# A change to a kernel

A Trainium2 kernel in raw Bass. Each change is traced through the code before it is run; then its result is given, and at the end why.

## The inputs

From the reference program:

~~~python
D_MODEL = 1024
BATCH = 1
SEQ = 256
DEPTH = 2
N_MIXERS = 2
D_FF = 2816
HG_HEADS = 8
HG_KEY = D_MODEL // HG_HEADS
HG_VAL = D_MODEL // HG_HEADS
HG_CHUNK = 64
FOX_HEADS = 16
FOX_HEAD_DIM = D_MODEL // FOX_HEADS
Q_BLOCK = 128
N_HG_LAYERS = (DEPTH + 1) // 2
N_FOX_LAYERS = DEPTH // 2
EPS = 1e-6
MASK_VALUE = -1e30
MIN_GATE = 1e-30
N_MEM = 256
N_MIXERS_2 = 3
HEAD_DIM = 64
MIX_HEADS = 12
MIX_WIDTH = MIX_HEADS * HEAD_DIM
XA_HEADS = 4
XA_WIDTH = XA_HEADS * HEAD_DIM
OUT_IN = MIX_WIDTH + XA_WIDTH
ROPE_THETA = 500000.0
ROT_DIM = HEAD_DIM // 4
LN_EPS = 1e-5
RMS_EPS = 1e-6
DEEPNORM_ALPHA = (2.0 * DEPTH) ** 0.25
DEEPNORM_BETA = (8.0 * DEPTH) ** -0.25
NSA_KV_HEADS = 4
NSA_GROUP = MIX_HEADS // NSA_KV_HEADS
NSA_KV_WIDTH = NSA_KV_HEADS * HEAD_DIM
CMP_LEN = 32
CMP_STRIDE = 16
CMP_HIDDEN = 128
SEL_BLOCK = 64
SEL_TOPK = 16
WINDOW = 512
NSA_QBLOCK = 32
NSA_IN = MIX_WIDTH + 6 * NSA_KV_WIDTH + 3 * MIX_HEADS + XA_WIDTH
MLA_Q_RANK = 256
MLA_KV_RANK = 128
def setup_inputs(seed=0):
    out = dict(first_inputs(seed))
    for name, value in second_inputs(seed + 1).items():
        if name != "x":
            out[name + "_2"] = value
    return out
def setup_inputs(seed=0):
    import zlib
    import numpy as np
    out = dict(_drawn_inputs(seed))
    spreads = {}
    factors = {'fox_q_norm_g': 6.041,
     'fox_k_norm_g': 5.54,
     'nsa_cmp_pe_2': 7.529,
     'mla_q_norm_2': 8.0,
     'mla_kv_norm_2': 8.0,
     'moe_b_grp_2': 8.0,
     'moe_b_exp_2': 8.0}
    for name, (base, spread) in spreads.items():
        noise = np.random.default_rng([zlib.crc32(name.encode()), seed]).standard_normal(out[name].shape)
        drawn = base * np.exp(spread * noise) if base else spread * noise
        out[name] = __import__('jax').numpy.asarray(drawn.astype(out[name].dtype))
    for name, factor in factors.items():
        out[name] = (out[name] * factor).astype(out[name].dtype)
    return out
~~~

## The kernel

This version passes the check below. Parts that the changes do not touch are left out, as marked.

~~~python
from contextlib import ExitStack
import numpy as np
import concourse.bass as bass
from concourse import mybir
F32 = mybir.dt.float32
F32R = mybir.dt.float32r
BF16 = mybir.dt.bfloat16
I32 = mybir.dt.int32
U32 = mybir.dt.uint32
ALU = mybir.AluOpType
ACT = mybir.ActivationFunctionType
X_AXIS = mybir.AxisListType.X
# ... lines 13 to 15 left out
KD = D // P
# ... lines 17 to 31 left out
SLOTS = 3
# ... lines 33 to 56 left out
    for first, half, at in [(0, 8, C_ROTN), (64, 8, C_ROTN), (64, 16, C_ROTM)]:
# ... lines 58 to 88 left out
        self.sem, self.n = sem, 0
# ... lines 90 to 93 left out
    def wait(self, eng, n=None):
        eng.wait_ge(self.sem, self.n if n is None else n)
class Ring:
    def __init__(self, ctx, nc, slots):
        self.slots = slots
        self.full = [ctx.enter_context(nc.semaphore(f"slot_full_{s}")) for s in range(SLOTS)]
# ... lines 100 to 106 left out
    def slot(self, n):
# ... lines 108 to 114 left out
        self.psum = psum
# ... lines 116 to 146 left out
class Core:
    def __init__(self, ctx, nc, a):
# ... lines 149 to 188 left out
        self.psum = ctx.enter_context(nc.psum_tensor("banks", [P, 8, 512], F32))
# ... lines 190 to 198 left out
        self.xs_hi, self.xs_lo = s("xs_hi"), s("xs_lo")
# ... lines 200 to 208 left out
        self.moe = dict((n, s("moe_" + n)) for n in (
            "gu_used", "dn_used", "gu_hi", "dn_hi", "gu_lo", "dn_lo", "silu", "hidden", "turned", "ht_hi", "ht_lo",
            "gathered", "xs_hi", "xs_lo", "y_hi", "y_lo", "scattered", "added", "gate_copied",
# ... lines 212 to 259 left out
class Start:
# ... lines 261 to 268 left out
    def sp(self, eng):
        k, r = self.k, self.k.ring
        r.wait_free(eng, self.fill)
        xt = r.slot(self.fill)[:, 0:TT * D].rearrange("p (t d) -> p t d", t=TT)
# ... lines 273 to 288 left out
        for half in (0, HD):
# ... lines 290 to 299 left out
    def pe(self, pe):
# ... lines 301 to 303 left out
        xt = k.ring.slot(self.fill)
# ... lines 305 to 343 left out
        for kk in range(KD):
# ... lines 345 to 358 left out
        for kk in range(KD):
# ... lines 360 to 364 left out
class Ffn:
# ... lines 366 to 382 left out
    def sp(self, eng):
        k, r, half = self.k, self.k.ring, self.body // 2
        turns = (self.steps // 2) // half
        def load(f, i, more):
            n = self.fills[f]
            r.wait_free(eng, n, more)
            slot, full = r.slot(n), r.full[n % SLOTS]
            wg, wu, wd = self.sources(i, f)
            for at, src in ((0, wg), (1, wu)):
                eng.dma_start(slot[:, at * 2048:(at + 1) * 2048].rearrange("p (k n) -> p k n", k=KD),
                              src).then_inc(full, 16)
            eng.dma_start(slot[:, 4096:6144].rearrange("p (j n) -> p j n", j=2), wd).then_inc(full, 16)
# ... lines 395 to 399 left out
    def act_split(self, act, j, base, more):
        k, n = self.k, self.fills[j // 2]
        b, jj, raw = j % 2, j % 2, k.ring.slot(n)
# ... lines 403 to 410 left out
    def dve_split_gu(self, dve, j, base):
        k, n = self.k, self.fills[j // 2]
        b, jj, raw = j % 2, j % 2, k.ring.slot(n)
# ... lines 414 to 418 left out
    def dve_split_out(self, dve, j, base):
        k, n = self.k, self.fills[j // 2]
        b, jj, raw = j % 2, j % 2, k.ring.slot(n)
# ... lines 422 to 454 left out
    def pe_gate_up(self, pe, b, base, first=False):
# ... lines 456 to 458 left out
        for part in range(2):
            for kk in range(KD):
                if first and part == 0 and kk % 2 == 0:
                    pe.wait_ge(k.xs_lo, 4 * self.split + kk // 2 + 1)
# ... lines 463 to 479 left out
        for kk in range(KD):
# ... lines 481 to 507 left out
    def dve_input(self, dve):
        k = self.k
        for c in range(4):
# ... lines 511 to 514 left out
            ins.then_inc(k.xs_lo, 1)
# ... lines 516 to 602 left out
class Mixer:
# ... lines 604 to 611 left out
    def sp_blocks(self, eng, names=None):
        k, last = self.k, None
        for n, i, src in [self.block_fill[name] for name in names or self.block_fill]:
# ... lines 615 to 618 left out
            eng.dma_start(k.ring.slot(n)[:, i * 2048:i * 2048 + KD * width].rearrange("p (k n) -> p k n", k=KD),
                          src.rearrange("(k p) n -> p k n", p=P)).then_inc(k.ring.full[n % SLOTS], 16)
    def block(self, name):
        n, i, src = self.block_fill[name]
        width = src.shape[1]
        return n, self.k.ring.slot(n)[:, i * 2048:i * 2048 + KD * width].rearrange("p (k n) -> p k n", k=KD)
    def project(self, pe, out, w, moving, start=True):
        for kk in range(KD):
# ... lines 627 to 630 left out
        for kk in range(0, KD, per):
# ... lines 632 to 654 left out
    def pe_wait_input(self, pe):
        pe.wait_ge(self.k.xs_lo, 4 * self.in_split + 4)
# ... lines 657 to 661 left out
    def pe_tile(self, pe, out, made, n, x, split=None):
        for i, m in enumerate(made):
# ... lines 664 to 666 left out
            for j in range(per):
                kk = i * per + j
                if split is not None and kk % 2 == 0:
                    pe.wait_ge(self.k.xs_lo, 4 * split + kk // 2 + 1)
# ... lines 671 to 675 left out
        for made, n, to in self.jobs[name]:
# ... lines 677 to 696 left out
    def act_pieces(self, act, upto):
        k = self.k
        end = self.job_end[upto] if isinstance(upto, str) else upto
        while self.act_at < end:
# ... lines 701 to 706 left out
    def dve_pieces(self, dve, upto):
        k = self.k
        end = self.job_end[upto] if isinstance(upto, str) else upto
        while self.dve_at < end:
# ... lines 711 to 723 left out
    def dve_input(self, dve, src):
        k = self.k
        for c in range(4):
            cs = slice(2 * c, 2 * c + 2)
            dve.wait_ge(k.xs_hi, self.hi0 + c + 1)
            dve.tensor_tensor(k.half[0][:, cs], src[:, cs], k.half[1][:, cs].bitcast(F32), ALU.subtract).then_inc(k.xs_lo, 1)
# ... lines 730 to 743 left out
    def plan_out_pieces(self):
        self.in_pieces = len(self.piece_list)
        for n in range(KD):
            fill = self.out_fills[n // 4]
            w = self.k.ring.slot(fill)[:, 0:4096].rearrange("p (k n) -> p k n", k=KD)
            self.jobs[f"out{n}"] = self.plan_pieces(fill, w, slice((n % 4) * P, (n % 4 + 1) * P), 4)
            self.job_end[f"out{n}"] = len(self.piece_list)
    def sp_out(self, eng):
        k = self.k
        for half, n in enumerate(self.out_fills):
            k.ring.wait_free(eng, n)
            eng.dma_start(k.ring.slot(n)[:, 0:4096].rearrange("p (k n) -> p k n", k=KD),
# ... lines 756 to 761 left out
    def dve_out(self, dve, scale=1.0):
        k = self.k
        self.dve_pieces(dve, self.in_pieces + PIECES)
        for c in range(4):
            cs = slice(2 * c, 2 * c + 2)
            dve.wait_ge(k.xs_hi, self.hi0 + 4 + c + 1)
            dve.tensor_tensor(k.half[1][:, cs], k.cat[:, cs], k.half[0][:, cs].bitcast(F32), ALU.subtract).then_inc(k.xs_lo, 1)
# ... lines 769 to 774 left out
class Hgrn2(Mixer):
    STEPS, PER_STEP = 16, 2
    def __init__(self, k, norm):
# ... lines 778 to 788 left out
        for h, n in enumerate(self.v_fills):
            self.plan_rows([f"hg_v{h}0", f"hg_v{h}1"], n, k.ring.slot(n)[:, 0:4096].rearrange("p (k n) -> p k n", k=KD), 512)
# ... lines 791 to 796 left out
        self.q, self.kk, self.f, self.g = part(0), part(1), part(2), part(3)
# ... lines 798 to 809 left out
    def sp(self, eng):
        k = self.k
        self.sp_blocks(eng)
        for half, n in enumerate(self.v_fills):
            k.ring.wait_free(eng, n)
            eng.dma_start(k.ring.slot(n)[:, 0:4096].rearrange("p (k n) -> p k n", k=KD),
# ... lines 816 to 818 left out
    def halves(self, t, n):
        return t.rearrange("p h (b a l) -> p h b a l", a=2, l=1 << n)
    def step_banks(self, level, group):
        psum = self.k.psum
# ... lines 823 to 866 left out
        for half in range(2):
# ... lines 868 to 949 left out
        by = self.decay[level][:, hs].rearrange("p h (b a) -> p h b a", a=2)
# ... lines 951 to 966 left out
        to = self.score[:, ms].rearrange("p m (b a l) -> p m b a l", a=2, l=L)[:, :, :, 1, :]
# ... lines 968 to 1048 left out
        for step in range(n + self.VALUE_LAG):
# ... lines 1050 to 1066 left out
        for half in range(2):
# ... lines 1068 to 1073 left out
        for half in range(2):
# ... lines 1075 to 1110 left out
        for step in range(n + self.COPY_LAG):
# ... lines 1112 to 1128 left out
        for step in range(n + self.COPY_LAG):
# ... lines 1130 to 1149 left out
        for half, u in enumerate(self.pairs[i]):
# ... lines 1151 to 1180 left out
class Fox(Attention):
    def __init__(self, k, norm):
# ... lines 1183 to 1196 left out
        for h, n in enumerate(self.v_fills):
            self.plan_rows([f"fox_v{h}0", f"fox_v{h}1"], n, k.ring.slot(n)[:, 0:4096].rearrange("p (k n) -> p k n", k=KD), 512)
# ... lines 1199 to 1201 left out
        self.q, self.kk, self.g = part(0), part(1), part(2)
# ... lines 1203 to 1221 left out
    def sp(self, eng):
        k = self.k
        self.sp_blocks(eng)
        for half, n in enumerate(self.v_fills):
            k.ring.wait_free(eng, n)
            eng.dma_start(k.ring.slot(n)[:, 0:4096].rearrange("p (k n) -> p k n", k=KD),
# ... lines 1228 to 1236 left out
        for kk in range(KD):
# ... lines 1238 to 1259 left out
        for half in range(2):
# ... lines 1261 to 1362 left out
        for half in range(2):
# ... lines 1364 to 1373 left out
        self.angle, self.turns, self.half = (k.arena[:, n * 512:(n + 1) * 512].rearrange("p (r t) -> p r t", r=2) for n in range(3))
# ... lines 1375 to 1379 left out
        act.activation(self.half, self.angle, ACT.Sin, scale=0.5).then_inc(self.sined, 1)
# ... lines 1381 to 1395 left out
        for step in steps:
# ... lines 1397 to 1407 left out
        self.before = k.x_turns
# ... lines 1409 to 1422 left out
        for kk in range(KD):
# ... lines 1424 to 1428 left out
        for kk in range(KD):
# ... lines 1430 to 1479 left out
        for kk in (KD - 2, KD - 1):
# ... lines 1481 to 1486 left out
class MemoryRows:
# ... lines 1488 to 1496 left out
    def sp(self, eng):
        k, n = self.k, self.fill
        k.ring.wait_free(eng, n)
        slot, full = k.ring.slot(n), k.ring.full[n % SLOTS]
        eng.dma_start(slot[:, 0:2048].rearrange("p (t d) -> p t d", t=TT), k.a["mem_2"].rearrange("o (t p) d -> p (o t) d", p=P)).then_inc(full, 16)
        eng.dma_start(slot[:, 2048:6144].rearrange("p (k n) -> p k n", k=KD),
                      k.a["mem_w_kv_2"][self.layer].rearrange("(k p) n -> p k n", p=P)).then_inc(full, 16)
    def pe_turned(self, pe):
        k, b, name = self.k, self.k.banks, self.name
        k.ring.wait_full(pe, self.fill)
        slot = k.ring.slot(self.fill)
        for q in range(4):
            out = b.claim(pe, f"{name}_mt{q}")
            for n in range(4):
                kk, t = 2 * q + n // 2, n % 2
                last = pe.transpose(out[:, n * P:(n + 1) * P], slot[:, t * D + kk * P:t * D + (kk + 1) * P], k.ident)
            b.filled(last, f"{name}_mt{q}")
    def pe_products(self, pe):
        k, b, name = self.k, self.k.banks, self.name
        w = k.ring.slot(self.fill)[:, 2048:6144].rearrange("p (k n) -> p k n", k=KD)
# ... lines 1517 to 1535 left out
        for part, to in (("mk", self.mk), ("mv", self.mv)):
# ... lines 1537 to 1563 left out
class Nsa(Memory):
# ... lines 1565 to 1628 left out
    def sp(self, eng):
# ... lines 1630 to 1634 left out
        eng.dma_start(k.ring.slot(n)[:, 0:4096].rearrange("p (v l n) -> p v l n", v=2, l=16),
# ... lines 1636 to 1638 left out
    def pe(self, pe):
# ... lines 1640 to 1646 left out
        def hidden():
            k.ring.wait_full(pe, self.w1_fill)
            w1 = k.ring.slot(self.w1_fill)[:, 0:4096].rearrange("p (v l n) -> p v l n", v=2, l=16)
# ... lines 1650 to 1686 left out
        for half in range(2):
# ... lines 1688 to 1792 left out
        after = dict(zip(("kw", "q0", "q1", "q2", "xq"), enumerate(self.rotated)))
# ... lines 1794 to 1822 left out
        for half in range(2):
# ... lines 1824 to 1852 left out
        for v, to in enumerate((self.kc2, self.vc2)):
# ... lines 1854 to 1861 left out
class Mla(Memory):
    def __init__(self, k, memory):
# ... lines 1864 to 1866 left out
        self.q, self.kk, self.v = cut(0, P, MLA_H, T), cut(3072, P, MLA_H, T), cut(6144, P, TT, MLA_H * HD)
# ... lines 1868 to 1875 left out
        source = self.in_fill, k.ring.slot(self.in_fill)[:, 0:KD * 672].rearrange("p (k n) -> p k n", k=KD)
# ... lines 1877 to 1895 left out
    def sp(self, eng):
        k, r, a = self.k, self.k.ring, self.k.a
        r.wait_free(eng, self.in_fill)
        eng.dma_start(r.slot(self.in_fill)[:, 0:KD * 672].rearrange("p (k n) -> p k n", k=KD),
                      a["mla_w_in_2"][0].rearrange("(k p) n -> p k n", p=P)).then_inc(r.full[self.in_fill % SLOTS], 16)
        r.wait_free(eng, self.up_fill)
        slot, full = r.slot(self.up_fill), r.full[self.up_fill % SLOTS]
        eng.dma_start(slot[:, 0:2304].rearrange("p (k n) -> p k n", k=2),
                      a["mla_w_uq_2"][0].rearrange("(k p) n -> p k n", p=P)).then_inc(full, 16)
        eng.dma_start(slot[:, 2304:3840], a["mla_w_ukv_2"][0]).then_inc(full, 16)
        self.sp_out(eng)
    def pe(self, pe):
# ... lines 1908 to 1920 left out
        slot = k.ring.slot(self.up_fill)
        uq = slot[:, 0:2304].rearrange("p (k n) -> p k n", k=2)
        ukv = slot[:, 2304:3840].rearrange("p (h n) -> p h n", h=MLA_H)
# ... lines 1924 to 2010 left out
class Moe:
    GROUPS, SLOTS_N, STEPS, TURN = G_N, G_N + 1, 2 * E_G, 2 * E_G + 1
    def __init__(self, k, layer, norm):
# ... lines 2014 to 2020 left out
        self.slot0, self.step0, self.gather0 = (layer * n for n in (self.SLOTS_N, self.SLOTS_N * self.STEPS, self.SLOTS_N + 1))
# ... lines 2022 to 2024 left out
        self.sem = k.moe
# ... lines 2026 to 2028 left out
        self.logits, self.group, self.chosen, self.first = cut(0, 20), cut(40, 4), cut(48, 4), cut(56, 4)
        self.exp_g, self.exp_e, self.best, self.rank1 = cut(64, 4), cut(72, 4), cut(80, 4), cut(88, 4)
        self.picked = sq[:, 96:128].rearrange("p (t g j) -> p t g j", t=2, g=4)
        self.second = cut(168, 4)
        self.cols = [cut(128 + 2 * n, 1) for n in range(8)]
        self.pos = cut(144, self.SLOTS_N + 1)
        self.over = sq[0:1, 160:164]
        self.place_t = k.place_t
        self.place = wide[:, 0:2 * 6 * P].rearrange("p (t n) -> p t n", t=2)
        self.gates = wide[:, 1536:1536 + 25].rearrange("p (i e) -> p i e", e=E_G + 1)
        self.slot_gates = wide[:, 1564:1569]
        self.tok = k.wide[:, 0].rearrange("p k t -> p (k t)").rearrange("p (t d) -> p t d", t=TT)
        pieces = lambda t: t[:].rearrange("p a n -> p (a n)").rearrange("p (m n) -> p m n", n=1024)
        self.w_hi, self.w_lo = pieces(k.w_hi), pieces(k.w_lo)
        x = lambda t: flat(t[:])[:, 0:D].rearrange("p (k n) -> p k n", n=P)
        self.x_hi, self.x_lo = x(k.x_hi), x(k.x_lo)
    def load(self, eng, base, group, i):
        k, r, layer = self.k, self.k.ring, self.layer
        rows = lambda s: (ds(group * E_G + s // 2, 1), slice(s % 2 * 256, (s % 2 + 1) * 256))
        for f in range(self.TURN):
            n = self.fills[base + f]
            slot, full = r.slot(n), r.full[n % SLOTS]
            r.wait_free(eng, n, i * (self.TURN // SLOTS))
            if f < self.STEPS:
                e, cols = rows(f)
                for at, w in ((0, k.a["moe_w_gate_2"]), (1, k.a["moe_w_up_2"])):
                    eng.dma_start(slot[:, at * 2048:(at + 1) * 2048].rearrange("p (k n) -> p k n", k=KD),
                                  w[layer][e, :, cols].rearrange("o (k q) n -> q (o k) n", q=P)).then_inc(full, 16)
            if f:
                e, cols = rows(f - 1)
                eng.dma_start(slot[:, 4096:6144].rearrange("p (j n) -> p j n", j=2),
                              k.a["moe_w_down_2"][layer][e, cols, :].rearrange("o (j q) n -> q (o j) n", q=P)).then_inc(full, 16)
    def sp(self, eng):
        k, r = self.k, self.k.ring
        with eng.Fori(0, self.GROUPS) as i:
            self.load(eng, 0, i, i)
        count = self.load_plan(eng)
        group = eng.value_load(k.plan[0:1, 1:2], min_val=0, max_val=G_N - 1)
        at = self.GROUPS * self.TURN
        with eng.If(count > self.GROUPS):
            self.load(eng, at, group, 0)
        with eng.If(count <= self.GROUPS):
            for s in range(SLOTS):
                n = self.fills[at - SLOTS + s]
                r.wait_full(eng, n)
                eng.sem_inc(r.full[n % SLOTS], self.landed[s])
    def wait_full(self, eng, f, i):
        self.k.ring.wait_full(eng, self.fills[f], i * self.landed[f % SLOTS])
    def load_plan(self, eng):
        k = self.k
        eng.wait_ge(self.sem["planned"], self.layer + 1)
        return eng.value_load(k.plan[0:1, 0:1], min_val=self.GROUPS, max_val=self.SLOTS_N)
    def slots(self, eng, count, work, skip):
        with eng.Fori(0, self.SLOTS_N) as i:
            with eng.If(i < count):
                work(eng, i, count)
            with eng.If(i >= count):
                skip(eng, i)
    def step(self, i, s):
        return i * self.STEPS + (self.step0 + s)
    def pe(self, pe):
        k, b, name, sem = self.k, self.k.banks, self.name, self.sem
        pe.wait_ge(k.small_ready, k.small_all)
        out = b.claim(pe, name + "lg")
        for kk in range(KD):
            if kk % 2 == 0:
                pe.wait_ge(k.x_ready, 4 * (self.turn - 1) + kk // 2 + 1)
            for t in range(TT):
                last = pe.matmul(out[:, t * 20:(t + 1) * 20], k.x[:, kk, t * P:(t + 1) * P], k.w_route[:, self.layer, kk],
                                 start=kk == 0 and t == 0, stop=kk == KD - 1, skip_group_check=True)
            k.keep_busy(pe, k.psum[:, 0, :], 1, 256)
        b.filled(last, name + "lg")
        for q in (0, 2, 1):
            self.pe_x_turned(pe, q)
        pe.wait_ge(sem["grouped"], self.layer + 1)
        out = b.claim(pe, name + "rank")
        both = self.group.rearrange("p t n -> p (t n)")
        pe.matmul(out[:, 0:8], k.const(C_BEFORE, P), both, start=True, stop=False, skip_group_check=True)
        pe.matmul(out[:, 4:12], k.ones, both, start=False, stop=False, skip_group_check=True)
        b.filled(pe.matmul(out[:, 8:12], k.ones, self.group[:, 0], start=False, stop=True, skip_group_check=True), name + "rank")
# ... lines 2109 to 2115 stand in the diff
            for n in range(4 * q, min(4 * q + 4, 2 * self.SLOTS_N)):
                i, t = n // 2, n % 2
                last = pe.transpose(out[:, (n % 4) * P:(n % 4 + 1) * P], self.place[:, t, i * P:(i + 1) * P], k.ident)
            b.filled(last, f"{name}st{q}")
        k.keep_busy(pe, k.psum[:, 0, :], 6)
        pe.wait_ge(sem["gates"], self.layer + 1)
        out = b.claim(pe, name + "gates")
        for i in range(self.SLOTS_N):
            for t in range(TT):
                last = pe.matmul(out[:, i * E_G:(i + 1) * E_G], self.place[:, t, i * P:(i + 1) * P], self.best[:, t], start=t == 0, stop=t == 1)
        b.filled(last, name + "gates")
        k.keep_busy(pe, k.psum[:, 0, :], 4)
        count = self.load_plan(pe)
        for n in ("st0", "st1", "st2", "gates"):
            b.wait_read(pe, name + n)
        self.slots(pe, count, self.pe_slot, self.pe_skip)
    def pe_x_turned(self, pe, q):
        k, b = self.k, self.k.banks
        out = b.claim(pe, f"{self.name}x{q}")
        for n in range(4):
# ... lines 2136 to 2146 stand in the diff
            out = k.psum[:, 2 + kk // 4, (kk % 4) * P:(kk % 4 + 1) * P]
            for t in range(TT):
                last = pe.matmul(out, self.tok[:, t, kk * P:(kk + 1) * P], self.place[:, t, at], start=t == 0, stop=t == 1)
            if kk % 4 == 3:
                last.then_inc(self.sem["gathered"], 1)
    def pe_three(self, pe, out, m_hi, m_lo, w_hi, w_lo, start, stop):
        pe.matmul(out, m_hi, w_hi, start=start, stop=False, skip_group_check=True)
        pe.matmul(out, m_lo, w_hi, start=False, stop=False, skip_group_check=True)
        return pe.matmul(out, m_hi, w_lo, start=False, stop=stop, skip_group_check=True)
    def pe_gate_up(self, pe, s, p, n):
        pe.wait_ge(self.sem["gu_lo"], n * 4 + (p + 1))
        for kk in (2 * p, 2 * p + 1):
            at = slice((kk % 2) * 512, (kk % 2 + 1) * 512)
            last = self.pe_three(pe, self.k.psum[:, 4 + s % 2, :], self.x_hi[:, kk], self.x_lo[:, kk],
                                 self.w_hi[:, p, at], self.w_lo[:, p, at], kk == 0, kk == KD - 1)
        last.then_inc(self.sem["gu_used"], 1)
    def pe_turn(self, pe, s, n):
        k, sem = self.k, self.sem
        pe.wait_ge(sem["hidden"], n + 3)
        pe.wait_ge(sem["ht_lo"], n + 1)
        for j in range(2):
            last = pe.transpose(k.psum[:, 6 + s % 2, j * P:(j + 1) * P], k.h32[:, s % 2, j * P:(j + 1) * P], k.ident)
        last.then_inc(sem["turned"], 1)
    def pe_down(self, pe, s, n):
        k, sem = self.k, self.sem
        pe.wait_ge(sem["ht_lo"], n + 3)
        for j in range(2):
            pe.wait_ge(sem["dn_lo"], n * 2 + (j + 1))
            for c in range(2):
                at, h = slice(c * 512, (c + 1) * 512), slice(j * P, (j + 1) * P)
                last = self.pe_three(pe, k.psum[:, c, :], k.h_hi[:, s % 2, h], k.h_lo[:, s % 2, h],
                                     self.w_hi[:, 4 + j, at], self.w_lo[:, 4 + j, at],
                                     s == 0 and j == 0, s == self.STEPS - 1 and j == 1)
            last.then_inc(sem["dn_used"], 1)
    def pe_slot(self, pe, i, count):
        k, sem = self.k, self.sem
        end = self.STEPS - 1
        pe.wait_ge(sem["xs_lo"], i * 2 + (2 * self.gather0 + 2))
        for s in range(self.STEPS):
            pe.wait_ge(sem["hidden"], self.step(i, s) + 1)
            for p in range(4):
                self.pe_gate_up(pe, s, p, self.step(i, s))
                if s and p == 1:
                    if s == 1:
                        pe.wait_ge(sem["added"], i * 4 + (4 * self.slot0 + 4))
                    self.pe_turn(pe, s - 1, self.step(i, s - 1))
# ... lines 2193 to 2211 stand in the diff
        for n, by in (("gu_used", 32), ("dn_used", 16), ("turned", 8), ("gathered", 2), ("scattered", 4)):
            pe.sem_inc(sem[n], by)
    def act(self, act):
        k, b, name, sem = self.k, self.k.banks, self.name, self.sem
        for q in (0, 2, 1, 3):
            src = b.wait(act, f"{name}x{q}")
            b.read(act.activation(self.tok[:, q // 2, (q % 2) * 512:(q % 2 + 1) * 512], src, ACT.Copy), f"{name}x{q}")
        for n, to in enumerate((self.exp_g, self.exp_e)):
            act.wait_ge(sem["shifted"], 2 * self.layer + n + 1)
            act.activation(to, to, ACT.Exp).then_inc(sem["exped"], 1)
        self.act_tokens(act, 0)
        for q in range(3):
            w = min(512, self.SLOTS_N * T - q * 512)
            src = b.wait(act, f"{name}st{q}")
            b.read(act.activation(self.place_t[:, q * 512:q * 512 + w], src[:, 0:w], ACT.Copy), f"{name}st{q}")
        count = self.load_plan(act)
        src = b.wait(act, name + "gates")[:, 0:20].rearrange("p (i e) -> p i e", e=E_G)
        b.read(act.activation(self.gates[:, :, 0:E_G], src, ACT.Copy), name + "gates")
        self.slots(act, count, self.act_slot, self.act_skip)
    def act_first(self, act):
# ... lines 2232 to 2240 stand in the diff
    def piece(self, s, p, w=None):
        raw = self.k.ring.slot(self.fills[s if p < 4 else s + 1])
        if p < 4:
            if w is not None:
                return w[:, p].rearrange("p (k u n) -> p k u n", k=2, u=2)
            return raw[:, 0:4096].rearrange("p (u k n) -> p k u n", u=2, k=KD)[:, 2 * p:2 * p + 2]
        return raw[:, p * 1024:(p + 1) * 1024] if w is None else w[:, p]
    def act_piece(self, act, s, p, n):
        sem = self.sem
        kind, j, per = ("gu", p, 4) if p < 4 else ("dn", p - 4, 2)
        act.wait_ge(sem[kind + "_used"], n * per + (j + 1))
        act.activation(self.piece(s, p, self.w_hi), self.piece(s, p), ACT.Copy).then_inc(sem[kind + "_hi"], 1)
    def act_silu(self, act, s, n):
        k, sem = self.k, self.sem
        act.wait_ge(sem["gu_used"], n * 4 + 8)
        act.wait_ge(sem["hidden"], n + 1)
        act.activation(k.sg[:, s % 2], k.psum[:, 4 + s % 2, 0:T], ACT.Silu).then_inc(sem["silu"], 1)
    def act_turned(self, act, s, n):
        k, sem = self.k, self.sem
        act.wait_ge(sem["turned"], n + 3)
        act.activation(k.h_hi[:, s % 2], k.psum[:, 6 + s % 2, 0:T], ACT.Copy).then_inc(sem["ht_hi"], 1)
    def act_slot(self, act, i, count):
        k, end = self.k, self.STEPS - 1
        for s in range(1, self.STEPS):
            self.wait_full(act, s, i)
            for p in range(4):
                if p == 2:
                    self.act_silu(act, s - 1, self.step(i, s - 1))
                self.act_piece(act, s, p, self.step(i, s))
            for p in (4, 5):
                self.act_piece(act, s - 1, p, self.step(i, s - 1))
# ... lines 2272 to 2280 stand in the diff
            self.act_end(act, i, False)
    def act_end(self, act, i, ahead):
        k, sem, end = self.k, self.sem, self.STEPS - 1
# ... lines 2284 to 2301 stand in the diff
        k = self.k
        self.dve_route(dve)
        count = self.load_plan(dve)
        self.slots(dve, count, self.dve_slot, self.dve_skip)
        dve.wait_ge(self.sem["added"], 4 * (self.slot0 + self.SLOTS_N) + 4)
        dve.sem_inc(k.x_ready, 4)
    def dve_first(self, dve, parts):
        for p in parts:
            self.dve_piece(dve, 0, p, self.step0)
        if 3 in parts:
            dve.wait_ge(self.sem["gu_lo"], self.step0 * 4 + 4)
            self.dve_release(dve, 0)
    def dve_route(self, dve):
        k, b, seq, sem, name = self.k, self.k.banks, self.k.dve_seq, self.sem, self.name
        def do(ins):
            seq.inc(ins)
            seq.wait(dve)
        def first_of(of, top, onehot):
            do(dve.tensor_tensor(self.first, of, wide(top), ALU.is_equal))
            do(dve.tensor_tensor(self.first, self.first, k.const(C_FIRST, 4).unsqueeze(1).to_broadcast([P, TT, 4]), ALU.mult))
            do(dve.tensor_reduce(self.cols[7], self.first, X_AXIS, ALU.max))
            return dve.tensor_tensor(onehot, self.first, wide(self.cols[7]), ALU.is_equal)
        top, total, top_e, two, both = self.cols[0:5]
        wide = lambda t: t.to_broadcast([P, TT, 4])
        dve.memset(self.pos, 0.0)
        dve.memset(self.gates[:, :, E_G:E_G + 1], 1.0)
        src = b.wait(dve, name + "lg")[:, 0:40].rearrange("p (t n) -> p t n", t=2)
        do(dve.tensor_tensor(self.logits, src, k.b_route[:, self.layer].unsqueeze(1).to_broadcast([P, TT, 20]), ALU.add))
        b.release(dve, name + "lg")
        groups = self.logits[:, :, 0:4]
        do(dve.tensor_reduce(top, groups, X_AXIS, ALU.max))
        first_of(groups, top, self.group).then_inc(sem["grouped"], 1)
        dve.wait_ge(sem["grouped"], self.layer + 1)
        dve.tensor_tensor(self.exp_g, groups, wide(top), ALU.subtract).then_inc(sem["shifted"], 1)
        experts = self.logits[:, :, 4:20].rearrange("p t (g j) -> p t g j", g=4)
        do(dve.tensor_tensor(self.picked, experts, self.group.unsqueeze(3).to_broadcast([P, TT, 4, 4]), ALU.mult))
        do(dve.tensor_reduce(self.chosen, self.picked.rearrange("p t g j -> p t j g"), X_AXIS, ALU.add))
        do(dve.tensor_reduce(top_e, self.chosen, X_AXIS, ALU.max))
        dve.tensor_tensor(self.exp_e, self.chosen, wide(top_e), ALU.subtract).then_inc(sem["shifted"], 1)
        src = b.wait(dve, name + "rank")
        ranks = src[:, 0:8].rearrange("p (t g) -> p t g", t=2)
        do(dve.scalar_tensor_tensor(out=self.pos[:, :, 0:4], in0=ranks, scalar=1.0, in1=self.group, op0=ALU.add, op1=ALU.mult))
        for t in range(TT):
            dve.tensor_scalar(self.place[:, t, 0:P], k.const(C_IOTA, P), self.pos[:, t, 0:1], None, ALU.is_equal).then_inc(sem["placed"], 1)
        do(dve.tensor_reduce(self.cols[6], self.pos[:, :, 0:4], X_AXIS, ALU.add))
        do(dve.tensor_scalar(self.pos[:, :, 4:5], self.cols[6], -float(P), None, ALU.add))
        for t in range(TT):
            dve.tensor_tensor(self.place[:, t, P:6 * P].rearrange("p (i n) -> p i n", n=P),
                              k.const(C_IOTA, P).unsqueeze(1).to_broadcast([P, 5, P]),
                              self.pos[:, t, 1:6].unsqueeze(2).to_broadcast([P, 5, P]), ALU.is_equal).then_inc(sem["spread"], 1)
        do(dve.scalar_tensor_tensor(out=self.over, in0=src[0:1, 8:12], scalar=float(P), in1=k.const(C_LAST, 4, 1),
                                    op0=ALU.is_gt, op1=ALU.mult))
        b.release(dve, name + "rank")
        do(first_of(self.chosen, top_e, self.best))
        do(dve.scalar_tensor_tensor(out=self.second, in0=self.best, scalar=2 * NEG_BIG / 6, in1=self.chosen, op0=ALU.mult, op1=ALU.add))
        do(dve.tensor_reduce(two, self.second, X_AXIS, ALU.max))
        do(first_of(self.second, two, self.second))
        do(dve.tensor_tensor(self.best, self.best, self.second, ALU.add))
        dve.wait_ge(sem["exped"], 2 * self.layer + 2)
        do(dve.tensor_reduce(total, self.exp_g, X_AXIS, ALU.add))
        do(dve.tensor_tensor(self.best, self.best, self.exp_e, ALU.mult))
        do(dve.tensor_reduce(both, self.best, X_AXIS, ALU.add))
        do(dve.tensor_tensor(both, both, total, ALU.mult))
        do(dve.reciprocal(both, both))
        dve.tensor_tensor(self.best, self.best, wide(both), ALU.mult).then_inc(sem["gates"], 1)
        do(dve.memset(self.gates[:, 0:1, E_G:E_G + 1], ALPHA))
        do(dve.tensor_reduce(self.over[:, 0:1], self.over, X_AXIS, ALU.min))
        do(dve.tensor_scalar(k.plan[:, 0:1], self.over[:, 0:1], 0.0, float(G_N), ALU.is_lt, ALU.add))
# ... lines 2370 to 2378 stand in the diff
    def dve_piece(self, dve, s, p, n):
        sem = self.sem
        kind, j, per = ("gu", p, 4) if p < 4 else ("dn", p - 4, 2)
        dve.wait_ge(sem[kind + "_hi"], n * per + (j + 1))
        dve.tensor_tensor(self.piece(s, p, self.w_lo), self.piece(s, p), self.piece(s, p, self.w_hi.bitcast(F32)),
                          ALU.subtract).then_inc(sem[kind + "_lo"], 1)
    def dve_hidden(self, dve, s, n):
        k, sem = self.k, self.sem
        dve.wait_ge(sem["silu"], n + 1)
        dve.wait_ge(sem["turned"], n + 1)
        dve.scalar_tensor_tensor(out=k.h32[:, s % 2], in0=k.psum[:, 4 + s % 2, T:2 * T], scalar=self.slot_gates[:, s // 2:s // 2 + 1],
                                 in1=k.sg[:, s % 2], op0=ALU.mult, op1=ALU.mult).then_inc(sem["hidden"], 1)
    def dve_turned(self, dve, s, n):
        k, sem = self.k, self.sem
        dve.wait_ge(sem["ht_hi"], n + 1)
        dve.tensor_tensor(k.h_lo[:, s % 2], k.psum[:, 6 + s % 2, 0:T], k.h_hi[:, s % 2].bitcast(F32), ALU.subtract).then_inc(sem["ht_lo"], 1)
    def dve_release(self, dve, f):
        dve.sem_inc(self.k.ring.free[self.fills[f] % SLOTS], 1)
    def dve_slot(self, dve, i, count):
        k, sem, end = self.k, self.sem, self.STEPS - 1
        dve.wait_ge(sem["added"], i * 4 + (4 * self.slot0 + 4))
        dve.tensor_tensor(self.slot_gates.unsqueeze(1), self.gates[:, ds(i, 1), :], k.const(C_ONES, E_G + 1).unsqueeze(1),
                          ALU.mult).then_inc(sem["gate_copied"], 1)
        dve.wait_ge(sem["gate_copied"], i + (self.slot0 + 1))
        for s in range(1, self.STEPS):
            for p in range(4):
                if p == 2:
                    self.dve_hidden(dve, s - 1, self.step(i, s - 1))
                self.dve_piece(dve, s, p, self.step(i, s))
            for p in (4, 5):
                self.dve_piece(dve, s - 1, p, self.step(i, s - 1))
            dve.wait_ge(sem["dn_lo"], self.step(i, s - 1) * 2 + 2)
# ... lines 2411 to 2421 stand in the diff
            self.dve_end(dve, i, False)
    def dve_end(self, dve, i, ahead):
# ... lines 2424 to 2430 stand in the diff
        for c in range(2):
# ... lines 2432 to 2437 stand in the diff
            dve.wait_ge(sem["gu_lo"], self.step(i + 1, 0) * 4 + 4)
            self.dve_release(dve, 0)
        for c in range(4):
            cs = slice(2 * c, 2 * c + 2)
            dve.wait_ge(sem["scattered"], i * 4 + (4 * self.slot0 + c + 1))
            dve.wait_ge(sem["added"], i * 4 + (4 * self.slot0 + c + 1))
            dve.scalar_tensor_tensor(out=k.x[:, cs], in0=k.x[:, cs], scalar=self.slot_gates[:, E_G:E_G + 1],
                                     in1=self.scatter_bank(c).rearrange("p (k t) -> p k t", t=T),
                                     op0=ALU.mult, op1=ALU.add).then_inc(sem["added"], 1)
    def dve_skip(self, dve, i):
        k, sem = self.k, self.sem
        dve.wait_ge(sem["added"], i * 4 + (4 * self.slot0 + 4))
        for n, by in (("gu_lo", 32), ("dn_lo", 16), ("hidden", 8), ("ht_lo", 8), ("xs_lo", 2), ("y_lo", 2), ("added", 4),
                      ("gate_copied", 1)):
            dve.sem_inc(sem[n], by)
        for free in k.ring.free:
            dve.sem_inc(free, self.TURN // SLOTS)
    def pool(self, pool):
        pass
def make_stages(k, stages):
    a = k.a
    made = []
    order = [
        lambda: Ffn(k, FF // P, swiglu_sources(a, 0, 0), 0),
        lambda: Hgrn2(k, RmsNorm(k, 1)),
        lambda: Ffn(k, FF // P, swiglu_sources(a, 0, 1), 2),
        lambda: Ffn(k, FF // P, swiglu_sources(a, 1, 0), 3),
        lambda: Fox(k, RmsNorm(k, 4)),
        lambda: Ffn(k, FF // P, swiglu_sources(a, 1, 1), 5),
        lambda: Nsa(k),
        lambda: LayerNorm(k, 0),
        lambda: Moe(k, 0, made[-1]),
        lambda: LayerNorm(k, 1, MemoryRows(k, 1, "mla", (11008, 11520, 12032, 0))),
        lambda: Mla(k, made[-1].memory),
        lambda: LayerNorm(k, 2),
        lambda: Moe(k, 1, made[-1]),
        lambda: LayerNorm(k, 3),
    ]
    for n, make in enumerate(order[:stages]):
        made.append(make())
    return made
NAMES = ['x', 'norm_g', 'ffn_w_in', 'ffn_w_out', 'hg_w_in', 'hg_lb_logits', 'hg_out_norm_g', 'hg_w_out', 'fox_w_in',
         'fox_b_f', 'fox_q_norm_g', 'fox_k_norm_g', 'fox_w_out', 'mem_2', 'positions_2', 'nsa_w_in_2',
         'nsa_cmp_pe_2', 'nsa_cmp_w1_2', 'nsa_cmp_w2_2', 'mla_w_in_2', 'mla_q_norm_2', 'mla_w_uq_2',
         'mla_kv_norm_2', 'mla_w_ukv_2', 'mem_w_kv_2', 'w_out_2', 'ln_g_2', 'ln_b_2', 'moe_w_grp_2', 'moe_b_grp_2',
         'moe_w_exp_2', 'moe_b_exp_2', 'moe_w_gate_2', 'moe_w_up_2', 'moe_w_down_2']
def build(nc, a, stages=99):
    with ExitStack() as ctx:
        k = Core(ctx, nc, a)
        start = Start(k)
        made = make_stages(k, stages)
        finish = Finish(k)
        block = ctx.enter_context(nc.Block())
        @block.sync
        def _(sp):
            start.sp(sp)
            for stage in made:
                stage.sp(sp)
            finish.sp(sp)
        @block.scalar
        def _(act):
            start.act_dma(act)
            act.wait_ge(k.ident_ready, 16)
            for stage in made:
                stage.act(act)
        @block.vector
        def _(dve):
            for sem in k.ring.free:
                dve.sem_inc(sem, 1)
            dve.sem_inc(k.gu_ready, 2)
            dve.sem_inc(k.out_used, 2)
            dve.sem_inc(k.h_ready, 2)
            dve.sem_inc(k.piece_used, PIECES)
            for name, free in (("gu_used", 4), ("dn_used", 2), ("hidden", 2), ("turned", 2), ("ht_lo", 2), ("added", 4)):
                dve.sem_inc(k.moe[name], free)
            start.dve(dve)
            for stage in made:
                stage.dve(dve)
            finish.dve(dve)
        @block.gpsimd
# ... lines 2518 to 2539 left out
~~~

## The check

Each version is built for the chip and then run in the instruction-level simulator with its race detector on. The run must end, and the outputs must be finite and agree with the reference within bounds. A version can fail by a data race, a semaphore race, a deadlock, NaN or inf, wrong values, a read of memory that it has not written, or a refusal by the build. The simulator fills memory that was never written with NaN and refuses most reads of bytes that still belong to an earlier tile.

## Change 1, to the kernel above

~~~diff
--- before.py
+++ after.py
@@ -2109,7 +2109,8 @@
         self.pe_x_turned(pe, 3)
         k.keep_busy(pe, k.psum[:, 0, :], 4, 256)
         pe.wait_ge(sem["placed"], 2 * self.layer + 2)
-        self.pe_gather(pe, 0)
+        for half in range(2):
+            self.pe_gather(pe, 0, half)
         pe.wait_ge(sem["spread"], 2 * self.layer + 2)
         for q in range(3):
             out = b.claim(pe, f"{name}st{q}")
@@ -2136,11 +2137,11 @@
             t, kk = q // 2, (q % 2) * 4 + n
             last = pe.transpose(out[:, n * P:(n + 1) * P], k.x[:, kk, t * P:(t + 1) * P], k.ident)
         b.filled(last, f"{self.name}x{q}")
-    def pe_gather(self, pe, slot):
+    def pe_gather(self, pe, slot, half):
         k, b = self.k, self.k.banks
         first = isinstance(slot, int)
         at = slice(0, P) if first else ds(slot * P, P)
-        for kk in range(KD):
+        for kk in range(4 * half, 4 * half + 4):
             if first and kk % 4 == 0:
                 b.wait_read(pe, f"{self.name}x{kk // 4}")
                 b.wait_read(pe, f"{self.name}x{2 + kk // 4}")
@@ -2193,19 +2194,22 @@
             if s:
                 self.pe_down(pe, s - 1, self.step(i, s - 1))
         self.pe_turn(pe, end, self.step(i, end))
-        self.pe_gather(pe, i + 1)
+        self.pe_gather(pe, i + 1, 0)
         self.pe_down(pe, end, self.step(i, end))
-        pe.wait_ge(sem["xs_lo"], i * 2 + (2 * self.gather0 + 4))
+        self.pe_gather(pe, i + 1, 1)
+        pe.wait_ge(sem["xs_lo"], i * 2 + (2 * self.gather0 + 3))
         for kk in range(KD):
             if kk % 4 == 0:
                 pe.wait_ge(sem["y_lo"], i * 2 + (2 * self.slot0 + kk // 4 + 1))
+            if kk == KD - 2:
+                pe.wait_ge(sem["xs_lo"], i * 2 + (2 * self.gather0 + 4))
             out, cols = self.scatter_bank(kk // 2)[:, (kk % 2) * T:(kk % 2 + 1) * T], slice(kk * P, (kk + 1) * P)
             pe.matmul(out, k.y_hi[:, cols], self.place_t[:, ds(i * T, T)], start=True, stop=False)
             last = pe.matmul(out, k.y_lo[:, cols], self.place_t[:, ds(i * T, T)], start=False, stop=True)
             if kk % 2:
                 last.then_inc(sem["scattered"], 1)
     def scatter_bank(self, c):
-        return self.k.psum[:, (2, 3, 6, 7)[c], :]
+        return self.k.psum[:, (2, 6, 7, 3)[c], :]
     def pe_skip(self, pe, i):
         sem = self.sem
         pe.wait_ge(sem["scattered"], i * 4 + 4 * self.slot0)
@@ -2232,9 +2236,9 @@
         self.wait_full(act, 0, 0)
         for p in range(4):
             self.act_piece(act, 0, p, self.step0)
-    def act_tokens(self, act, gather):
+    def act_tokens(self, act, gather, halves=(0, 1)):
         k, sem = self.k, self.sem
-        for c in range(2):
+        for c in halves:
             act.wait_ge(sem["gathered"], gather * 2 + (2 * self.gather0 + c + 1))
             act.activation(self.x_hi[:, 4 * c:4 * c + 4], k.psum[:, 2 + c, :].rearrange("p (k n) -> p k n", n=P),
                            ACT.Copy).then_inc(sem["xs_hi"], 1)
@@ -2272,9 +2276,9 @@
             self.act_turned(act, s - 1, self.step(i, s - 1))
         self.act_silu(act, end, self.step(i, end))
         self.wait_full(act, end + 1, i)
-        for p in (4, 5):
-            self.act_piece(act, end, p, self.step(i, end))
+        self.act_piece(act, end, 4, self.step(i, end))
         self.act_turned(act, end, self.step(i, end))
+        self.act_piece(act, end, 5, self.step(i, end))
         with act.If(i + 1 < count):
             self.act_end(act, i, True)
         with act.If(i + 1 >= count):
@@ -2284,18 +2288,20 @@
         if ahead:
             self.wait_full(act, 0, i + 1)
             self.act_piece(act, 0, 0, self.step(i + 1, 0))
-        self.act_tokens(act, i + 1)
+        self.act_tokens(act, i + 1, (0,))
         if ahead:
             self.act_piece(act, 0, 1, self.step(i + 1, 0))
         act.wait_ge(sem["dn_used"], self.step(i, end) * 2 + 4)
         for c in range(2):
             act.activation(k.y_hi[:, c * 512:(c + 1) * 512], k.psum[:, c, :], ACT.Copy).then_inc(sem["y_hi"], 1)
+        self.act_tokens(act, i + 1, (1,))
         if ahead:
             for p in (2, 3):
                 self.act_piece(act, 0, p, self.step(i + 1, 0))
     def act_skip(self, act, i):
         sem = self.sem
         act.wait_ge(sem["y_hi"], i * 2 + 2 * self.slot0)
+        act.wait_ge(sem["xs_lo"], i * 2 + (2 * self.gather0 + 2))
         for n, by in (("gu_hi", 32), ("dn_hi", 16), ("silu", 8), ("ht_hi", 8), ("xs_hi", 2), ("y_hi", 2)):
             act.sem_inc(sem[n], by)
     def dve(self, dve):
@@ -2370,9 +2376,9 @@
         dve.tensor_scalar(k.plan[:, 1:2], self.over[:, 0:1], float(G_N), float(G_N - 1), ALU.add, ALU.min).then_inc(sem["planned"], 1)
         self.dve_tokens(dve, 0)
         b.wait_read(dve, name + "gates")
-    def dve_tokens(self, dve, gather):
+    def dve_tokens(self, dve, gather, halves=(0, 1)):
         k, sem = self.k, self.sem
-        for c in range(2):
+        for c in halves:
             dve.wait_ge(sem["xs_hi"], gather * 2 + (2 * self.gather0 + c + 1))
             dve.tensor_tensor(self.x_lo[:, 4 * c:4 * c + 4], k.psum[:, 2 + c, :].rearrange("p (k n) -> p k n", n=P),
                               self.x_hi[:, 4 * c:4 * c + 4].bitcast(F32), ALU.subtract).then_inc(sem["xs_lo"], 1)
@@ -2411,11 +2417,11 @@
             self.dve_release(dve, s)
             self.dve_turned(dve, s - 1, self.step(i, s - 1))
         self.dve_hidden(dve, end, self.step(i, end))
-        for p in (4, 5):
-            self.dve_piece(dve, end, p, self.step(i, end))
+        self.dve_piece(dve, end, 4, self.step(i, end))
+        self.dve_turned(dve, end, self.step(i, end))
+        self.dve_piece(dve, end, 5, self.step(i, end))
         dve.wait_ge(sem["dn_lo"], self.step(i, end) * 2 + 2)
         self.dve_release(dve, end + 1)
-        self.dve_turned(dve, end, self.step(i, end))
         with dve.If(i + 1 < count):
             self.dve_end(dve, i, True)
         with dve.If(i + 1 >= count):
@@ -2424,7 +2430,7 @@
         k, sem, end = self.k, self.sem, self.STEPS - 1
         if ahead:
             self.dve_piece(dve, 0, 0, self.step(i + 1, 0))
-        self.dve_tokens(dve, i + 1)
+        self.dve_tokens(dve, i + 1, (0,))
         if ahead:
             self.dve_piece(dve, 0, 1, self.step(i + 1, 0))
         dve.wait_ge(sem["dn_used"], self.step(i, end) * 2 + 4)
@@ -2432,6 +2438,7 @@
             at = slice(c * 512, (c + 1) * 512)
             dve.wait_ge(sem["y_hi"], i * 2 + (2 * self.slot0 + c + 1))
             dve.tensor_tensor(k.y_lo[:, at], k.psum[:, c, :], k.y_hi[:, at].bitcast(F32), ALU.subtract).then_inc(sem["y_lo"], 1)
+        self.dve_tokens(dve, i + 1, (1,))
         if ahead:
             for p in (2, 3):
                 self.dve_piece(dve, 0, p, self.step(i + 1, 0))
~~~

### Trace

1. The hunks, in order.
   - `pe`: the first gather becomes two calls, half 0 and half 1.
   - `pe_gather`: `kk` covers 4*half to 4*half+3. Half 0 is bank 2, half 1 is bank 3, and each gives one `gathered`.
   - `pe_slot`: half 0 stays before the last `pe_down` and half 1 moves after it. The scatter waits on `xs_lo` +3 first and +4 at kk = 6. `scatter_bank` becomes (2, 6, 7, 3).
   - `act_tokens`: a `halves` argument.
   - `act_slot`: the order is piece 4, turned, piece 5 for the last step.
   - `act_end`: tokens half 1 move after the `y_hi` copies. `act_skip` gains a wait on `xs_lo`.
   - `dve_tokens`, `dve_slot`, `dve_end`: the same reorderings on the Vector side.

2. First gather. Half 0 runs kk = 0..3 and meets `first and kk % 4 == 0` at 0; half 1 meets it at 4. Both `wait_read` pairs (x0/x2, then x1/x3) still run, and `gathered` rises at kk = 3 and 7. This is the same instruction sequence as before. `act_tokens(act, 0)` and `dve_tokens(dve, 0)` keep the default (0, 1). Identical, so closed.

3. Does half 1 in the loop overwrite bank 3 while it is still read? Earlier readers are the token copies of gather i and the add of slot i-1, whose c = 3 is now bank 3. For the tokens, `pe_slot` opens with `pe.wait_ge(sem["xs_lo"], i * 2 + (2 * self.gather0 + 2))`: at i = 0, layer 0 this is 2, both Vector subtractions done, each of which waited on `xs_hi`. For the adds, at s == 1 PE waits `added` >= 4i + 4*slot0 + 4. With the initial 4, at i = 1 that is 8 = 4 + 4 adds of slot 0. Both precede the gathers. At i = 4 the numbers are 10 and 20, the same relation. The gather column is `ds((i+1)*P, P)`, at most 5*P..6*P, and `place` has 6*P columns. Closed.

4. Do the token writes hit `x_hi` or `x_lo` while PE reads them? ACT writes half c after `gathered` >= 2(i+1) + 2*gather0 + c + 1, carried by a gather matmul issued after every `pe_gate_up` of slot i. The Trainium skill's TensorE page says matmuls complete in program order, so the gate/up reads are over. `x_lo` is written after `xs_hi`, hence later still. Only the weight loads are pulled ahead there, and those read the operands earlier, not later.

5. Scatter banks. kk 0,1 go to bank 2; 2,3 to bank 6; 4,5 to bank 7; 6,7 to bank 3.
   - Bank 2 last held gather half 0. The wait is 2i + 2*gather0 + 3; at i = 0, gather0 = 0 it is 3, the first subtraction of gather 1. That one ran after ACT's copy, so both readers are finished.
   - Bank 3 held half 1. At kk = KD - 2 = 6 the wait is 4, the second subtraction.
   - Banks 6 and 7 held `turned` data of steps 6 and 7 (`6 + s % 2`). `pe_down(end)` waited `ht_lo` >= n + 3, which with the initial 2 means n + 1 real reads, so the final `dve_turned` is done, and it waited on `ht_hi`. Both are free.
   The Vector add uses the same `scatter_bank(c)` and waits `scattered` c + 1, so writer and reader agree on the map.

6. Could two engines meet in one bank? While PE scatters bank 2, ACT may copy bank 3 or bank 1; while DVE adds from bank 6, PE writes 7. PE reaches bank 3 only after `xs_lo` +4. PE writing gather bank 3 overlaps ACT or DVE reading bank 2 or 0/1. The PSUM page's rule of separation by bank is met. Banks 0 and 1 are next written at s = 1 of the next slot, after both `y_lo` waits at kk = 0 and 4.

7. Does the new order form a cycle in the last step? With n the last step:
   - ACT piece 4 needs `dn_used` >= 2n + 1, from j = 0 of the previous down. ACT turned needs `turned` >= n + 3, from PE's last `pe_turn`. That needs `hidden` n + 3, which DVE gives before piece 4, and the previous down, whose pieces DVE already split in the loop.
   - DVE piece 4 needs `dn_hi` 2n + 1, given before ACT's turned. `dve_turned` needs `ht_hi`, given before ACT's piece 5. DVE piece 5 follows.
   - PE down j = 0 needs `ht_lo` n + 3 and piece 4; j = 1 needs piece 5. Nothing on ACT or DVE before those waits on this down: piece 5 needs `dn_used` 2n + 2, from the previous down's j = 1.
   No cycle. The release of `end + 1` still follows `dn_lo` >= 2n + 2.

8. Does `act_end`/`dve_end` cycle with PE? Tokens 0 need gather half 0, issued before the last down. Then both engines wait `dn_used` 2n + 4, which PE reaches without them. `y_hi`/`y_lo` follow. Tokens 1 need gather half 1, issued straight after the down with no wait. PE's kk = 6 wait needs tokens 1 on DVE, which stand before pieces 2, 3 and the adds. The pieces for the next slot need `gu_used` of step 7 only. No cycle, with or without `ahead`.

9. Skip path, only i = 4 since `min_val=self.GROUPS`. ACT's last datapath instruction is now tokens half 1, after `y_hi`, so the `y_hi` wait no longer proves that its `xs_hi` increment has landed before `act.sem_inc(sem["xs_hi"], 2)`. The new wait is `xs_lo` >= 8 + 2*gather0 + 2 = 10 at layer 0: gathers 0..4 give exactly 10. It implies DVE's `xs_hi` waits are past, so those increments cannot stand in for one another. Can DVE's skip increments of `xs_lo` satisfy this wait instead? `dve_skip` first waits `added` for all of slot 3, which comes after its token subtractions, so `xs_lo` is already 10 when the 2 are added. The wait's value is always met by the real increments.

10. `pe_skip` adds 2 to `gathered` after `scattered` 4i. The last scatter passed `xs_lo` +4, so ACT's `gathered` waits are over. `dve_skip`'s other sums are unchanged, and so are the per-slot totals: `gathered` 2, `xs_hi` 2, `xs_lo` 2, `y_hi` 2. Layer 1 starts from the same totals, gather0 = 6 and slot0 = 5.

11. Does the next stage meet unfinished work? DVE waits `added` 4*(slot0+5)+4 before `x_ready`; the last add follows `scattered` 4, hence `xs_lo` +4, hence ACT's last token copy. Some claims on PE in the following norm are among the left-out lines. The set of scatter banks {2, 3, 6, 7} and the awaited `added` total are the same; only the order of adding changed.

12. Values. The c-th pair of `kk` still goes to `k.x[:, 2c:2c+2]`. Each `start=True` begins a 128- or 256-column region whose own group closes before the next starts in that bank, so clearing the bank's bits loses no open sum. `y_hi` is copied from banks 0 and 1 after `dn_used`, unchanged.

13. Forecast. No fault was found. The riskiest new access is the scatter into bank 2 while tokens half 1 are still outstanding, closed by the `+ 3` wait together with `(2, 6, 7, 3)`, which puts bank 3 behind the `+ 4` wait. The riskiest counter is `xs_hi` on the skip path, closed by the added `xs_lo` wait. The residual doubt is in the left-out claims of the next stage and how the detector judges that new wait. The version should pass.

Verdict before the run: it passes the check (chance of passing: 87 in 100).

### Result

The version passed the check.

## Why change 1 passed

A near version failed with a semaphore race:

~~~text
SemaphoreRace: Activation (I-2941) increments semaphore 151:moe_xs_hi from 10 to 12 and is not ordered after DVE (I-6330)'s wait for it >= 10, which can be met by Activation (I-2927) (incremented it to 10) and also by this update: on hardware the wait may pass after either.
~~~

From that version to this one:

~~~diff
--- before.py
+++ after.py
@@ -2302,4 +2302,5 @@
         sem = self.sem
         act.wait_ge(sem["y_hi"], i * 2 + 2 * self.slot0)
+        act.wait_ge(sem["xs_lo"], i * 2 + (2 * self.gather0 + 2))
         for n, by in (("gu_hi", 32), ("dn_hi", 16), ("silu", 8), ("ht_hi", 8), ("xs_hi", 2), ("y_hi", 2)):
             act.sem_inc(sem[n], by)
~~~

The weak point is `act_skip`. ACT's last `xs_hi` increments now come from token copies of half 1, issued after the `y_hi` copies. So `act.wait_ge(sem["y_hi"], i * 2 + 2 * self.slot0)` no longer shows that those copies are complete when the sequencer adds 2 to `xs_hi`.

The near version has only that wait. Its message shows the skip update taking `moe_xs_hi` from 10 to 12, unordered after DVE's wait for >= 10, which I-2927 can meet and the update I-2941 can meet too. The `y_hi` wait still covers the half 0 copy, so the count is at least 9 there; at 9, the added 2 could let DVE subtract before the half 1 copy has finished (not run on a chip).

The one differing line waits for `xs_lo` >= 2i + 2*gather0 + 2. At i = 4, layer 0, that is 10, exactly the two subtractions of each of gathers 0 to 4. Each follows DVE's own `xs_hi` wait, so both waits are past before the update. DVE's own skip adds to `xs_lo` only after `added` reaches 20, when 10 is already there.

The rule behind the message: an update that could also meet a wait must be ordered after that wait or after the increments that the wait counts. The PSUM page agrees that a sequencer's update does not prove that earlier engine work has completed.

The trace in hindsight. Step 9 decided it. It saw that `y_hi` "no longer proves that its `xs_hi` increment has landed", computed the new wait as 8 + 2 = 10, and excluded DVE's skip update as a way to meet it. The near version's message confirms the semaphore, `moe_xs_hi`, and gives its values, 10 and 12, which the trace did not state; the 10 in step 9 is the count of `xs_lo`. Step 11 left the next stage's bank claims open because those lines are left out, and step 13 doubted how the detector judges the new wait; the pass settles both for the simulator's schedule and checks, not for a chip.

To carry over. When engine work is moved past the instruction whose semaphore a skip branch waits on, check each semaphore that the branch bumps: its real increments must have landed or the other engine's waits on it must be past before the bump.
